# A change to a kernel

A Trainium2 kernel in Tile for eight cores. Each change is traced through the code before it is run; then its result is given, and at the end why.

## The inputs

From the reference program:

~~~python
D_MODEL = 2048
BATCH = 1
SEQ = 512
DEPTH = 1
CTX_LEN = 256
GRID_W = 64
D_MIX = D_MODEL
W_CONV = D_MIX // 2
W_LRU = D_MIX - W_CONV
N_CONV_GROUPS = 16
N_LRU_HEADS = 16
LRU_HEAD_DIM = W_LRU // N_LRU_HEADS
CONV_A_WIDTH = 3
CONV_A_LEFT = 1
CONV_B_WIDTH = 4
CONV_B_LEFT = 2
LRU_C = 8.0
N_DIR = 2
D_IN_PROJ = 4 * W_CONV + 2 * W_LRU
EPS = 1e-6
kernel_name = "hybrid_conv_rglru_parallel_heads_dit"
_drawn_inputs = setup_float32
def setup_float32(seed: int = 0) -> dict:
    key = jax.random.key(0)
    ks = jax.random.split(key, 20)
    f = jnp.float32
    nrm = lambda k, s, sc: jax.random.normal(k, s, f) * sc
    a0 = jax.random.uniform(ks[17], (DEPTH, N_DIR, W_LRU), f, 0.9, 0.999)
    s = a0 ** (1.0 / LRU_C)
    lru_lambda = jnp.log(s) - jnp.log1p(-s)
    return {
        "x": nrm(ks[0], (BATCH, SEQ, D_MODEL), 1.0),
        "c": nrm(ks[1], (BATCH, D_MODEL), 1.0),
        "ctx": nrm(ks[2], (BATCH, CTX_LEN, D_MODEL), 1.0),
        "c_ctx": nrm(ks[3], (D_MODEL,), 1.0),
        "norm_g": 1.0 + nrm(ks[4], (DEPTH, D_MODEL), 0.02),
        "w_ada": nrm(ks[5], (DEPTH, D_MODEL, 3 * D_MODEL), 0.5 * D_MODEL ** -0.5),
        "b_ada": nrm(ks[6], (DEPTH, 3 * D_MODEL), 0.02),
        "w_in": nrm(ks[7], (DEPTH, D_MODEL, D_IN_PROJ), D_MODEL ** -0.5),
        "w_conv_a": nrm(ks[8], (DEPTH, CONV_A_WIDTH, W_CONV), CONV_A_WIDTH ** -0.5),
        "w_conv_b": nrm(ks[9], (DEPTH, CONV_B_WIDTH, W_LRU), CONV_B_WIDTH ** -0.5),
        "b_conv_b": nrm(ks[10], (DEPTH, W_LRU), 0.02),
        "lru_wa": nrm(ks[11], (DEPTH, N_DIR, N_LRU_HEADS, LRU_HEAD_DIM, LRU_HEAD_DIM), LRU_HEAD_DIM ** -0.5),
        "lru_ba": nrm(ks[12], (DEPTH, N_DIR, W_LRU), 0.02),
        "lru_wx": nrm(ks[13], (DEPTH, N_DIR, N_LRU_HEADS, LRU_HEAD_DIM, LRU_HEAD_DIM), LRU_HEAD_DIM ** -0.5),
        "lru_bx": nrm(ks[14], (DEPTH, N_DIR, W_LRU), 0.02),
        "lru_lambda": lru_lambda,
        "w_out": nrm(ks[15], (DEPTH, D_MIX, D_MODEL), D_MIX ** -0.5),
        "final_g": 1.0 + nrm(ks[16], (D_MODEL,), 0.02),
    }
def setup_float32(seed=0):
    import zlib
    import numpy as np
    out = dict(_drawn_inputs(seed))
    spreads = {}
    factors = {'norm_g': 5.216,
     'lru_ba': 200.0,
     'lru_bx': 200.0,
     'final_g': 22.976,
     'ctx': 48.584,
     'c_ctx': 64.0,
     'b_conv_b': 64.0,
     'lru_lambda': 24.328,
     'w_conv_b': 7.345,
     'lru_wa': 8.0,
     'lru_wx': 8.0}
    for name, (base, spread) in spreads.items():
        noise = np.random.default_rng([zlib.crc32(name.encode()), seed]).standard_normal(out[name].shape)
        drawn = base * np.exp(spread * noise) if base else spread * noise
        out[name] = __import__('jax').numpy.asarray(drawn.astype(out[name].dtype))
    for name, factor in factors.items():
        out[name] = (out[name] * factor).astype(out[name].dtype)
    return out
def setup_inputs():
    return {k: jnp.asarray(v).astype(jnp.bfloat16) for k, v in setup_float32(0).items()}
~~~

## The kernel

This version passes the check below.

~~~python
import concourse.bass as bass
from concourse import mybir
from concourse.libnrt import CoreAddress, get_dma_mask_from_physical, logical_to_physical_core_id
from concourse.masks import make_identity
from concourse.replica_groups import get_cc_xor_peer_info
BF = mybir.dt.bfloat16
F32 = mybir.dt.float32
ACT = mybir.ActivationFunctionType
ALU = mybir.AluOpType
ALL = ("core_a", "core_b", "hbm")
COLS = ("hbm", "core_a", "core_b")
GROUPS = [list(range(8))]
EPS = 1e-6
POOL = [mybir.EngineType.Pool]
def input_shard_spec():
    return {
        "x": (None, None, "hbm"),
        "ctx": (None, None, "hbm"),
        "norm_g": (None, COLS),
        "w_in": (None, "hbm", None),
        "w_conv_a": (None, None, ALL),
        "w_conv_b": (None, None, ALL),
        "b_conv_b": (None, ALL),
        "lru_wa": (None, None, ALL, None, None),
        "lru_wx": (None, None, ALL, None, None),
        "lru_ba": (None, None, ALL),
        "lru_bx": (None, None, ALL),
        "lru_lambda": (None, None, ALL),
        "w_out": (None, None, COLS),
        "final_g": (COLS,),
    }
def physical(arm, rank):
    return logical_to_physical_core_id(arm.logical - arm.logical % 8 + rank, arm.node_id_4)
def kernel(tc, ins, outs):
    nc = tc.nc
    out = outs[0]
    with (
        tc.sbuf_pool(name="sb", bufs=1) as sb,
        tc.psum_pool(name="ps", bufs=1) as ps,
        tc.manual_schedule(),
    ):
        V, A, G, T = nc.vector, nc.scalar, nc.gpsimd, nc.tensor
        dma = nc.sync.dma_start
        def after(inst, other):
            tc.add_manual_dep(
                inst.ins, other.ins.name, mybir.DependencyInfo(mybir.DependencyClass.Sync, mybir.DependencyReason.DATA), reason="pace the loads"
            )
            return inst
        xt = [sb.tile([128, 1024], BF, name=f"xt{i}") for i in range(6)]
        crow = sb.tile([128, 2, 16], BF, name="crow")
        def xload(i):
            src = ins["x"][0, 128 * i : 128 * i + 128, :] if i < 4 else ins["ctx"][0, 128 * i - 512 : 128 * i - 384, :]
            return dma(out=xt[i][:], in_=src)
        wssf = sb.tile([128, 16, 2, 129], F32, name="wss")
        wss = wssf[:].bitcast(BF)
        rfinf = wssf[:].rearrange("p k s c -> p (k s) c")
        rfin = rfinf.bitcast(BF)
        rss = sb.tile([128, 6], F32, name="rss")
        allS = sb.tile([128, 8, 4], F32, name="allS")
        allH = sb.tile([128, 8, 4], F32, name="allH")
        rv_ = {s: sb.tile([128, 512], BF, name=f"rv{s}") for s in range(6)}
        rvc = sb.tile([128, 256], BF, name="rvc")
        rbias = sb.tile([128, 2], F32, name="rbias")
        yall = [sb.tile([128, 8, 512], BF, name="yall0"), sb.tile([128, 8, 512], BF, name="yall1")]
        G.memset(wssf[:, :, 0, 128:129], 0.0)
        prow = sb.tile([50, 128], BF, name="prow")
        lam = sb.tile([2, 128], BF, name="lam")
        xload(0)
        dma(out=xt[1][:, 0:512], in_=ins["x"][0, 128:256, 0:512])
        dma(out=crow[:, 0, :], in_=ins["c"][0, :].rearrange("(p k) -> p k", k=16))
        ident = sb.tile([128, 128], BF, name="ident")
        make_identity(nc, ident[:])
        G.dma_start(out=crow[:, 1, :], in_=ins["c_ctx"][:].rearrange("(p k) -> p k", k=16))
        G.dma_start(out=prow[0:2, :], in_=ins["norm_g"][0, :].rearrange("(j p) -> j p", p=128))
        dma(out=lam[:], in_=ins["lru_lambda"][0])
        dma(out=prow[2:50, :], in_=ins["b_ada"][0, :].rearrange("(j p) -> j p", p=128))
        prow2 = sb.tile([12, 128], BF, name="prow2")
        adav = ins["w_ada"][0, :, :].rearrange("(p k) c -> p k c", k=16)
        wgt = sb.tile([128, 16, 256], BF, name="wsc", tag="wgt")
        pidA = A.partition_id()
        colA = (pidA % 2) * 1024 + (pidA // 2) * 256
        for k0, k1 in ((0, 8), (8, 16)):
            A.dma_start(out=wgt[:, k0:k1, :], in_=adav[:, k0:k1, bass.ds(colA + 2048, 256)])
        pid = nc.sync.partition_id()
        jS = pid // 2
        colS = (pid % 2) * 1024 + jS * 256
        dma(out=xt[1][:, 512:1024], in_=ins["x"][0, 128:256, 512:1024])
        for i in range(2, 4):
            xload(i)
        win = [sb.tile([128, 8, 256], BF, name=f"win{s}", tag=f"win{s}") for s in range(6)]
        wv = ins["w_in"][0, :, :].rearrange("(k p) c -> p k c", p=128)
        def winload(s, k0=0, k1=8):
            return dma(out=win[s][:, k0:k1, :], in_=wv[:, k0:k1, bass.ds(jS * 256 + 1024 * s, 256)])
        winload(4, 0, 4)
        dma(out=prow2[0:2, :], in_=ins["lru_ba"][0])
        dma(out=prow2[2:4, :], in_=ins["lru_bx"][0])
        dma(out=prow2[4:7, :], in_=ins["w_conv_a"][0])
        dma(out=prow2[7:11, :], in_=ins["w_conv_b"][0])
        dma(out=prow2[11:12, :], in_=ins["b_conv_b"][:, :])
        pidV = V.partition_id()
        halfV = pidV % 2
        colV = halfV * 8 + (pidV // 2) * 2
        colX = (pidV // 2) * 256
        with tc.collective(
            replica_groups=GROUPS,
            shared_outs=[t[:] for t in (rss, allS, allH, rvc, rbias, *yall, *rv_.values(), wssf)],
            sems=20,
        ) as cc:
            def pair_send(dst, src, sem):
                for arm in tc.SwitchCoreId(POOL, n=128):
                    peer = get_cc_xor_peer_info(arm.logical, 1, node_id_4=arm.node_id_4)
                    cc.remote_dma(dst, src, remote_sem=cc.sems[sem], pid=peer.peer_pid, routing_id=peer.peer_routing_id, dma_engine_mask=peer.peer_dma_mask)
                cc.wait_inc(cc.sems[sem], 16, acquire=[dst])
            def allgather(dst, src, sem):
                inc = cc.remote_dma_broadcast_einops(dst, src, remote_sem=cc.sems[sem], repeat="R p f -> S p R f")
                cc.wait_inc(cc.sems[sem], inc, acquire=[dst])
            ones = sb.tile([128, 128], BF, name="ones")
            G.memset(ones[:], 1.0)
            eps = sb.tile([128, 1], F32, name="eps")
            G.memset(eps[:], EPS)
            mhalf = sb.tile([128, 6], F32, name="mhalf")
            G.memset(mhalf[:], -0.5)
            wbd = sb.tile([128, 2, 2, 128], BF, name="wbd")
            G.memset(wbd[:], 0.0)
            vl = sb.tile([128, 8, 67], BF, name="vl")
            vc = sb.tile([128, 259], BF, name="vc")
            G.memset(vl[:], 0.0)
            G.memset(vc[:], 0.0)
            tmask = sb.tile([12, 64], BF, name="tmask")
            G.memset(tmask[:], 1.0)
            for base, cm, st_ in ((-9, 1, 1), (72, -1, -1), (-7, 1, 0), (10, -1, 0)):
                G.affine_select(out=tmask[:], in_=tmask[:], pattern=[[st_, 64]], compare_op=ALU.is_ge, fill=0.0, base=base, channel_multiplier=cm)
            cu = sb.tile([128, 8, 66], BF, name="cu")
            G.memset(cu[:], 0.0)
            G.memset(wssf[:, :, 1, :], 0.0)
            junk = sb.tile([128, 1], F32, name="junk")
            sqa = sb.tile([128, 1024], BF, name="sqa")
            sqv = sb.tile([128, 1024], BF, name="sqv")
            ss = sb.tile([128, 6], F32, name="ss")
            rs = sb.tile([128, 6], F32, name="rs")
            def sumsq(i):
                if i not in (0, 1, 5):
                    return A.activation(sqa[:], xt[i][:], ACT.Square, accum_out=ss[:, i : i + 1])
                return V.scalar_tensor_tensor(sqv[:], xt[i][:], 1.0, xt[i][:], op0=ALU.mult, op1=ALU.mult, accum_out=ss[:, i : i + 1])
            def rstd(lo, hi):
                V.tensor_add(rs[:, lo:hi], ss[:, lo:hi], rss[:, lo:hi])
                V.tensor_scalar(rs[:, lo:hi], rs[:, lo:hi], 1.0 / 2048, EPS, op0=ALU.mult, op1=ALU.add)
                G.tensor_tensor(rs[:, lo:hi], rs[:, lo:hi], mhalf[:, lo:hi], op=ALU.pow)
            def bank(name, tag="B"):
                return ps.tile([128, 512], F32, name=name, tag=tag, bufs=4)
            warm = bank("warm")
            def spin(n):
                for _ in range(n):
                    T.matmul(warm[:].rearrange("p (a b) -> p a b", a=4), ident[:], ident[:].unsqueeze(1).broadcast_to([128, 4, 128]), start=True, stop=True)
            th = sb.tile([128, 2, 16], F32, name="th")
            sc2 = sb.tile([128, 16, 2], BF, name="sc2")
            ch = sb.tile([128, 2, 16], F32, name="ch")
            prm = sb.tile([128, 2], F32, name="prm")
            bad = sb.tile([128, 3, 2], F32, name="bad")
            b1 = sb.tile([128, 2], F32, name="b1")
            sp = sb.tile([128, 2], F32, name="sp")
            m4 = sb.tile([128, 2], F32, name="m4")
            p2 = sb.tile([128, 2], F32, name="p2")
            b1p = sb.tile([128, 2], F32, name="b1p")
            ppl = ps.tile([128, 52], BF, name="ppl", tag="B", bufs=4)
            ppr, plam = ppl[:, 0:50], ppl[:, 50:52]
            tpk = [ps.tile([128, 2, 512], BF, name=f"tpk{m}", tag="A", bufs=4) for m in range(4)]
            ms = sb.tile([128, 2, 2], F32, name="ms")
            msh = sb.tile([128, 2, 2], F32, name="msh")
            def ada(w, pa):
                for j in range(2):
                    for k in range(16):
                        last = T.matmul(pa[:, j, :], w[:, k, 128 * j : 128 * j + 128], sc2[:, k, :], start=(k == 0), stop=(k == 15))
                return last
            def xtrans(i):
                for k in range(8):
                    T.transpose(tpk[k // 2][:, k % 2, 128 * i : 128 * i + 128], xt[i][:, 128 * k : 128 * k + 128], ident[:])
            pa = [ps.tile([128, 2], F32, name=f"pa{j}", tag="B", bufs=4) for j in range(2)]
            pidT = T.partition_id()
            own = (pidT % 2) * 128
            oth = 128 - own
            colT = (pidT // 2) * 256
            spin(2)
            xtrans(0)
            spin(4)
            T.transpose(plam, lam[:], ident[0:2, 0:2])
            T.transpose(ppr, prow[:], ident[0:50, 0:50])
            A.activation(th[:], crow[:], ACT.Tanh, scale=0.5)
            A.activation(sp[:], plam, ACT.Softplus, scale=-1.0)
            A.activation(junk[:], eps[:], ACT.Tanh)
            sumsq(0)
            V.tensor_scalar(ch[:], crow[:], 0.5, None, op0=ALU.mult)
            for v in range(2):
                V.scalar_tensor_tensor(sc2[:, :, v], th[:, v, :], 1.0, ch[:, v, :], op0=ALU.add, op1=ALU.mult)
            V.tensor_copy(prm[:], ppr[:, 0:2])
            V.tensor_copy(bad[:], ppr[:, 2:50].rearrange("p (s q) -> p s q", s=3)[:, :, bass.ds(colV, 2)])
            V.tensor_scalar_add(b1[:], bad[:, 1, :], 1.0)
            V.tensor_mul(b1p[:], b1[:], prm[:])
            V.tensor_scalar_mul(m4[:], sp[:], -4.0)
            V.tensor_scalar_mul(p2[:], sp[:], 2.0)
            for k in range(16):
                if k == 8:
                    spin(5)
                for j in range(2):
                    lastpa = T.matmul(pa[j][:], wgt[:, k, 128 * j : 128 * j + 128], sc2[:, k, :], start=(k == 0), stop=(k == 15))
            A.activation(ms[:, 1, :], pa[1][:], ACT.Identity, scale=prm[:, 1:2], bias=b1p[:, 1:2])
            V.tensor_scalar(ms[:, 0, :], pa[0][:], b1[:, 0:1], prm[:, 0:1], op0=ALU.add, op1=ALU.mult)
            allgather(allS[:], ms[:].rearrange("p a b -> p (a b)"), 10)
            after(winload(4, 4, 8), lastpa)
            xload(4)
            xload(5)
            sumsq(1)
            for i in range(1, 4):
                xtrans(i)
            prq = sb.tile([128, 12], F32, name="prq")
            wt = sb.tile([128, 64], F32, name="wt")
            wtl = sb.tile([128, 2, 64], F32, name="wtl")
            hb = sb.tile([128, 4], F32, name="hb")
            wah = sb.tile([128, 3], F32, name="wah")
            dgb = sb.tile([128, 4, 128], BF, name="dgb")
            dga = sb.tile([128, 3, 128], BF, name="dga")
            wb = lambda j: prq[:, 7 + j : 8 + j]
            bcv = prq[:, 11:12]
            sumsq(2)
            sown = sb.tile([128, 4, 4], F32, name="sown")
            shown = sb.tile([128, 4, 4], F32, name="shown")
            half = lambda t: t[:].rearrange("p (j h) f -> p j h f", h=2)[:, :, bass.ds(halfV, 1), :].rearrange("p j h f -> p j (h f)")
            V.tensor_copy(sown[:], half(allS))
            sq3 = sumsq(3)
            pair_send(rss[:, 0:4], ss[:, 0:4], 0)
            scl = lambda t, k, v: t[:, k // 2, (k % 2) * 2 + v : (k % 2) * 2 + v + 1]
            hT = sb.tile([128, 8, 512], BF, name="hT")
            hT2 = sb.tile([128, 8, 512], BF, name="hT2")
            hTc = sb.tile([128, 8, 256], BF, name="hTc")
            for k in range(8):
                if k < 6:
                    V.tensor_scalar_mul(hT[:, k, :], tpk[k // 2][:, k % 2, :], scl(sown, k, 0))
                else:
                    A.activation(hT[:, k, :], tpk[k // 2][:, k % 2, :], ACT.Identity, scale=scl(sown, k, 0))
            def pmm(p, s, off, x, lo, n, last=True, ks=(0, 1, 2, 3, 4, 5, 6, 7), first=True):
                for k in ks:
                    T.matmul(p[:, 0:n], win[s][:, k, bass.ds(off, 128)], x[:, k, lo : lo + n], start=(first and k == ks[0]), stop=(k == ks[-1] and last))
            def fold(p, src, n=512):
                T.matmul(p[:, 0:n], ident[:], src, start=False, stop=True)
            def proj(s, off, x=None, last=True, **kw):
                p = bank(f"p{s}")
                pmm(p, s, off, hT2 if x is None else x, 0, 512, last, **kw)
                return p
            sn = {s: sb.tile([128, 512], BF, name=f"sn{s}") for s in range(6)}
            snc = sb.tile([128, 256], BF, name="snc")
            r8 = lambda ap: ap.rearrange("p (a b) -> p a b", a=8)
            after(dma(out=wss[:, 0:8, 0, 0:256], in_=adav[:, 0:8, bass.ds(colS, 256)]), sq3)
            dma(out=wss[:, 8:16, 0, 0:256], in_=adav[:, 8:16, bass.ds(colS, 256)])
            w5 = winload(5)
            pvp = proj(4, oth, hT, ks=(0, 1, 2, 3, 6, 4, 7, 5))
            ppr2 = ps.tile([128, 12], BF, name="ppr2", tag="B", bufs=4)
            T.transpose(ppr2[:], prow2[:], ident[0:12, 0:12])
            pwt = ps.tile([128, 64], F32, name="pwt", tag="B", bufs=4)
            T.matmul(pwt[:], prow2[:], tmask[:], start=True, stop=True)
            rstd(0, 4)
            V.tensor_copy(prq[:], ppr2[:])
            V.tensor_copy(wt[:], pwt[:])
            V.tensor_scalar_mul(hb[:], prq[:, 0:4], 0.5)
            V.tensor_scalar_mul(wah[:], prq[:, 4:7], 0.5)
            sumsq(4)
            ev4 = A.activation(sn[4][:], pvp[:], ACT.Identity)
            pair_send(rv_[4][:], sn[4][:], 2)
            dR = sb.tile([128, 6, 128], BF, name="dR")
            for i in range(4):
                V.tensor_scalar_mul(dR[:, i, :], ident[:], rs[:, i : i + 1])
            after(w5, sumsq(5))
            for j in range(2):
                G.tensor_scalar(dgb[:, j, :], ident[:], wb(j), None, op0=ALU.mult)
            pair_send(rss[:, 4:6], ss[:, 4:6], 1)
            for j in range(2, 4):
                G.tensor_scalar(dgb[:, j, :], ident[:], wb(j), None, op0=ALU.mult)
            tpc = [ps.tile([128, 4, 256], BF, name=f"tpc{m}", tag="A", bufs=4) for m in range(2)]
            for i in range(2):
                for k in range(8):
                    T.transpose(tpc[k // 4][:, k % 4, 128 * i : 128 * i + 128], xt[4 + i][:, 128 * k : 128 * k + 128], ident[:])
            pvo = bank("pvo")
            pmm(pvo, 4, own, hT, 0, 512, last=False, ks=(0, 1, 2, 3))
            pR = bank("pR", "A")
            T.matmul(pR[:], ones[:], dR[:, 0:4, :].rearrange("p a b -> p (a b)"), start=True, stop=True)
            pmm(pvo, 4, own, hT, 0, 512, last=False, ks=(4, 5, 6, 7), first=False)
            Rb = sb.tile([128, 768], BF, name="Rb")
            for k in range(4):
                V.tensor_scalar_mul(hTc[:, k, :], tpc[0][:, k, :], scl(sown, k, 1))
                A.activation(hTc[:, 4 + k, :], tpc[1][:, k, :], ACT.Identity, scale=scl(sown, 4 + k, 1))
                if k == 1:
                    A.activation(Rb[:, 0:512], pR[:], ACT.Identity)
            for k in range(4):
                V.tensor_mul(hT2[:, k, :], hT[:, k, :], Rb[:, 0:512])
                if k == 1:
                    rstd(4, 6)
            pah = ps.tile([128, 2, 2], F32, name="pah", tag="A", bufs=4)
            ada(wss[:, :, 0, :], pah)
            for j in range(2):
                lastmod = V.tensor_scalar(msh[:, j, :], pah[:, j, :], bad[:, 0, j : j + 1], None, op0=ALU.add)
            allgather(allH[:], msh[:].rearrange("p a b -> p (a b)"), 11)
            after(winload(3, 0, 4), lastmod)
            G.tensor_mul(hT2[:, 7, :], hT[:, 7, :], Rb[:, 0:512])
            fold(pvo, rv_[4][:])
            for i in (4, 5):
                V.tensor_scalar_mul(dR[:, i, :], ident[:], rs[:, i : i + 1])
            pcx = bank("pcx", "A")
            pmm(pcx, 4, oth, hTc, 0, 256)
            after(winload(3, 4, 8), A.activation(snc[:], pcx[:, 0:256], ACT.Identity))
            for h in range(2):
                for w, nm in enumerate(("lru_wa", "lru_wx")):
                    dma(out=wbd[64 * h : 64 * h + 64, :, w, 64 * h : 64 * h + 64], in_=ins[nm][0, :, h].rearrange("d i j -> i d j"))
            pair_send(rvc[:], snc[:], 5)
            pcv = bank("pcv", "A")
            pmm(pcv, 4, own, hTc, 0, 256)
            for k in (4, 5):
                V.tensor_mul(hT2[:, k, :], hT[:, k, :], Rb[:, 0:512])
            pRc = bank("pRc", "A")
            T.matmul(pRc[:, 0:256], ones[:], dR[:, 4:6, :].rearrange("p a b -> p (a b)"), start=True, stop=True)
            V.tensor_copy(shown[:], half(allH))
            shb = sb.tile([128, 8, 2], BF, name="shb")
            V.tensor_copy(shb[:].rearrange("p a v -> p (a v)"), shown[:].rearrange("p a b -> p (a b)"))
            def shift(k):
                if k in (4, 5, 6, 7):
                    A.activation(hT2[:, k, :], hT2[:, k, :], ACT.Identity, bias=scl(shown, k, 0))
                else:
                    (G if k == 3 else V).tensor_scalar(hT2[:, k, :], hT2[:, k, :], scl(shown, k, 0), None, op0=ALU.add)
            pbias = ps.tile([128, 2, 2], F32, name="pbias", tag="A", bufs=4)
            for m in range(2):
                for k in range(8):
                    T.matmul(pbias[:, m, :], win[4][:, k, 128 * m : 128 * m + 128], shb[:, k, :], start=(k == 0), stop=(k == 7))
            bsb = sb.tile([128, 2, 2], F32, name="bsb")
            V.tensor_mul(hT2[:, 6, :], hT[:, 6, :], Rb[:, 0:512])
            vcf = sb.tile([128, 256], F32, name="vcf")
            shift(0)
            shift(4)
            A.activation(Rb[:, 512:768], pRc[:, 0:256], ACT.Identity)
            shift(1)
            shift(3)
            V.tensor_copy(bsb[:, 1, :], pbias[:, bass.ds(1 - halfV, 1), :].rearrange("p a b -> p (a b)"))
            bcp = V.tensor_copy(bsb[:, 0, :], pbias[:, bass.ds(halfV, 1), :].rearrange("p a b -> p (a b)"))
            pair_send(rbias[:], bsb[:, 1, :], 4)
            shift(5)
            V.tensor_tensor(vl[:, :, 2:66], r8(pvo[:]), r8(Rb[:, 0:512]), op=ALU.mult)
            V.tensor_add(vcf[:], pcv[:, 0:256], rvc[:])
            btot = sb.tile([128, 2], F32, name="btot")
            V.tensor_add(btot[:], bsb[:, 0, :], rbias[:])
            V.tensor_mul(vc[:, 2:258], vcf[:], Rb[:, 512:768])
            V.tensor_scalar(wtl[:, 0, :], wt[:], btot[:, 0:1], bcv, op0=ALU.mult, op1=ALU.add)
            shift(6)
            shift(7)
            shift(2)
            for j in range(3):
                G.tensor_scalar(dga[:, j, :], ident[:], wah[:, j : j + 1], None, op0=ALU.mult)
            wgt = sb.tile([128, 16, 256], BF, name="wgt", tag="wgt")
            after(dma(out=wgt[:], in_=adav[:, :, bass.ds(colS + 4096, 256)]), bcp)
            pqp = bank("pqp")
            pmm(pqp, 5, oth, hT2, 0, 512, last=False, ks=(0, 4, 1, 5))
            pcl = bank("pcl", "A")
            for j in range(4):
                T.matmul(r8(pcl[:]), dgb[:, j, :], vl[:, :, j : j + 64], start=(j == 0), stop=(j == 3))
            pcc = bank("pcc", "A")
            for j in range(4):
                T.matmul(pcc[:, 0:256], dgb[:, j, :], vc[:, j : j + 256], start=(j == 0), stop=(j == 3))
            pmm(pqp, 5, oth, hT2, 0, 512, last=False, ks=(6, 2, 3), first=False)
            xb = sb.tile([128, 1024], BF, name="xb")
            V.tensor_tensor(r8(xb[:, 256:768]), r8(pcl[:]), wtl[:, 0, :].unsqueeze(1).broadcast_to([128, 8, 64]), op=ALU.add)
            V.tensor_scalar(wtl[:, 1, :], wt[:], btot[:, 1:2], bcv, op0=ALU.mult, op1=ALU.add)
            V.tensor_scalar(xb[:, 0:256], pcc[:, 0:256], wtl[:, 1, 32:33], None, op0=ALU.add)
            V.tensor_add(xb[:, 0:2], pcc[:, 0:2], wtl[:, 1, 0:2])
            V.tensor_add(xb[:, 254:256], pcc[:, 254:256], wtl[:, 1, 62:64])
            G.tensor_copy(xb[:, 768:1024], xb[:, 0:256])
            tg = [[sb.tile([128, 768], F32, name=f"tg{d}{w}") for w in range(2)] for d in range(2)]
            def gates(lat, d):
                lo_x, n = (256, 512) if lat else (0, 256)
                for w in range(2):
                    pg = bank("pg", "A")
                    T.matmul(pg[:, 0:n], wbd[:, d, w, :], xb[:, lo_x : lo_x + n], start=True, stop=True)
                    lo = (256 if d == 0 else 0) if lat else (0 if d == 0 else 512)
                    A.activation(tg[d][w][:, lo : lo + n], pg[:, 0:n], ACT.Tanh, scale=0.5, bias=hb[:, 2 * w + d : 2 * w + d + 1])
            gates(True, 0)
            pmm(pqp, 5, oth, hT2, 0, 512, ks=(7,), first=False)
            gates(False, 0)
            ev5 = V.tensor_copy(sn[5][:], pqp[:])
            pair_send(rv_[5][:], sn[5][:], 3)
            wout = sb.tile([128, 16, 256], BF, name="wout")
            wov = ins["w_out"][0, :, :].rearrange("(q p) c -> p q c", p=128)
            after(dma(out=wout[:, 8:16, :], in_=wov[:, 8:16, :]), ev5)
            dma(out=wout[:, 0:8, :], in_=wov[:, 0:8, :])
            for i in (1, 2, 0):
                winload(i)
            fgb = sb.tile([128, 256], BF, name="fgb")
            dma(out=fgb[:], in_=ins["final_g"][:].partition_broadcast(128))
            qn = sb.tile([128, 512], F32, name="qn")
            tq = sb.tile([128, 512], F32, name="tq")
            qs = sb.tile([128, 512], BF, name="qs")
            av = [sb.tile([128, 768], F32, name=f"av{d}") for d in range(2)]
            tau = [sb.tile([128, 768], F32, name=f"tau{d}") for d in range(2)]
            st = [sb.tile([128, 768], BF, name=f"st{d}") for d in range(2)]
            bv = [sb.tile([128, 768], BF, name=f"bv{d}") for d in range(2)]
            ix = [sb.tile([128, 768], BF, name=f"ix{d}") for d in range(2)]
            hv = [sb.tile([128, 768], BF, name=f"hv{d}") for d in range(2)]
            def decay(d):
                A.activation(av[d][:], tg[d][0][:], ACT.Exp, scale=m4[:, d : d + 1], bias=m4[:, d : d + 1])
                A.activation(tau[d][:], tg[d][0][:], ACT.Tanh, scale=p2[:, d : d + 1], bias=p2[:, d : d + 1])
                V.scalar_tensor_tensor(ix[d][:], tg[d][1][:], 1.0, xb[:, 256 * d : 256 * d + 768], op0=ALU.add, op1=ALU.mult)
                V.scalar_tensor_tensor(ix[d][:], av[d][:], 1.0, ix[d][:], op0=ALU.add, op1=ALU.mult)
            def drive(d):
                (G if d else V).tensor_mul(bv[d][:], ix[d][:], st[d][:])
            def scan(d):
                o = slice(None) if d == 0 else slice(None, None, -1)
                V.tensor_tensor_scan(hv[d][:, o], av[d][:, o], bv[d][:, o], 0.0, op0=ALU.mult, op1=ALU.add)
            gcol = sb.tile([128, 2], F32, name="gcol")
            dg = sb.tile([128, 2, 128], BF, name="dg")
            gtb = sb.tile([128, 256], BF, name="gtb")
            tgg = sb.tile([128, 512], F32, name="tgg")
            gs = sb.tile([128, 512], F32, name="gs")
            cs = sb.tile([128, 512], BF, name="cs")
            yb = sb.tile([128, 512], BF, name="yb")
            def gate_fold(lo, hi):
                for q in range(lo, hi):
                    G.tensor_mul(wout[:, q, :], wout[:, q, :], gtb[:])
            decay(0)
            pqo = proj(5, own)
            pgc = ps.tile([128, 2], F32, name="pgc", tag="B", bufs=4)
            for j in range(2):
                for k in range(16):
                    T.matmul(pgc[:, j : j + 1], wgt[:, k, 128 * j : 128 * j + 128], sc2[:, k, 0:1], start=(k == 0), stop=(k == 15))
            V.tensor_add(gcol[:], pgc[:], bad[:, 2, :])
            for j in range(2):
                V.tensor_scalar_mul(dg[:, j, :], ident[:], gcol[:, j : j + 1])
            gates(True, 1)
            gates(False, 1)
            pgp = bank("pgp")
            pmm(pgp, 3, oth, hT2, 0, 512, last=False, ks=(0, 1))
            pgr = ps.tile([128, 256], F32, name="pgr", tag="A", bufs=4)
            T.matmul(pgr[:], ones[:], dg[:].rearrange("p a b -> p (a b)"), start=True, stop=True)
            V.tensor_copy(gtb[:], pgr[:])
            V.tensor_add(qn[:], pqo[:], rv_[5][:])
            pmm(pgp, 3, oth, hT2, 0, 512, ks=(2, 3, 4, 5, 6, 7), first=False)
            decay(1)
            V.tensor_copy(sn[3][:], pgp[:])
            gate_fold(8, 13)
            pair_send(rv_[3][:], sn[3][:], 6)
            for d in range(2):
                A.activation(st[d][:], tau[d][:], ACT.Sqrt, scale=0.0625)
            gate_fold(13, 16)
            drive(1)
            A.activation(tq[:], qn[:], ACT.Tanh, scale=0.5)
            pcp = proj(1, oth)
            A.activation(sn[1][:], pcp[:], ACT.Identity)
            pair_send(rv_[1][:], sn[1][:], 7)
            pup = proj(2, oth)
            A.activation(sn[2][:], pup[:], ACT.Identity)
            pair_send(rv_[2][:], sn[2][:], 8)
            pbp = proj(0, oth)
            A.activation(sn[0][:], pbp[:], ACT.Identity)
            pair_send(rv_[0][:], sn[0][:], 9)
            pgo = proj(3, own)
            drive(0)
            scan(0)
            scan(1)
            gsum = sb.tile([128, 512], F32, name="gsum")
            V.scalar_tensor_tensor(qs[:], tq[:], 1.0, qn[:], op0=ALU.add, op1=ALU.mult)
            V.tensor_add(yb[:], hv[0][:, 256:768], hv[1][:, 0:512])
            V.tensor_mul(yb[:], yb[:], qs[:])
            pco_ = proj(1, own)
            hs = lambda t: slice(256 * t, 256 * t + 256)
            allgather(yall[1][:], yb[:], 12)
            V.tensor_add(gsum[:], pgo[:], rv_[3][:])
            A.activation(tgg[:], gsum[:], ACT.Tanh, scale=0.5)
            A.activation(junk[:], eps[:], ACT.Sqrt)
            V.tensor_add(cs[:], pco_[:], rv_[1][:])
            gate_fold(0, 8)
            V.scalar_tensor_tensor(gs[:], tgg[:], 1.0, gsum[:], op0=ALU.add, op1=ALU.mult)
            r4 = lambda ap: ap.rearrange("p (a b) -> p a b", a=4)
            ya = [sb.tile([128, 256], BF, name=f"ya{t}") for t in range(2)]
            bg = sb.tile([128, 512], BF, name="bg")
            su = sb.tile([128, 512], F32, name="su")
            sbb = sb.tile([128, 512], F32, name="sbb")
            for t in range(2):
                puo = bank("puo")
                pmm(puo, 2, own, hT2, 256 * t, 256)
                pbo = bank("pbo")
                pmm(pbo, 0, own, hT2, 256 * t, 256)
                ct = cu[:, 4 * t : 4 * t + 4, :]
                V.tensor_add(su[:, hs(t)], puo[:, 0:256], rv_[2][:, hs(t)])
                V.tensor_tensor(ct[:, :, 1:65], r4(su[:, hs(t)]), r4(cs[:, hs(t)]), op=ALU.mult)
                pz = bank("pz")
                for j in range(3):
                    T.matmul(r4(pz[:, 0:256]), dga[:, j, :], ct[:, :, j : j + 64], start=(j == 0), stop=(j == 2))
                V.tensor_add(sbb[:, hs(t)], pbo[:, 0:256], rv_[0][:, hs(t)])
                V.tensor_mul(bg[:, hs(t)], sbb[:, hs(t)], gs[:, hs(t)])
                V.tensor_mul(ya[t][:], pz[:, 0:256], bg[:, hs(t)])
                allgather(yall[0][:, :, hs(t)], ya[t][:], 13 + t)
            osbf = sb.tile([128, 4, 129], F32, name="osb")
            osb = osbf[:].bitcast(BF)
            sqo = sb.tile([128, 256], BF, name="sqo")
            po = [ps.tile([128, 256], F32, name=f"po{i}", tag="A", bufs=4) for i in range(4)]
            def out_b(i):
                if i == 3:
                    T.matmul(po[i][:], ident[:], xt[i][:, bass.ds(colT, 256)], start=True, stop=False)
                for r in range(8):
                    T.matmul(po[i][:], yall[1][:, r, 128 * i : 128 * i + 128], wout[:, 8 + r, :], start=(i < 3 and r == 0), stop=False)
            def out_a(i):
                for r in range(8):
                    T.matmul(po[i][:], yall[0][:, r, 128 * i : 128 * i + 128], wout[:, r, :], start=False, stop=(r == 7))
            xo = [sb.tile([128, 256], F32, name=f"xo{i}") for i in range(3)]
            tot = sb.tile([128, 4], F32, name="tot")
            fin = [sb.tile([128, 8, 256], BF, name=f"fin{i}", tag=f"win{(4, 5, 3, 1)[i]}") for i in range(4)]
            def ship(i):
                res = po[i]
                if i < 3:
                    res = xo[i]
                    V.tensor_add(res[:], po[i][:], xt[i][:, bass.ds(colX, 256)])
                A.activation(sqo[:], res[:], ACT.Square, accum_out=osbf[:, i, 128:129])
                V.tensor_mul(osb[:, i, 0:256], res[:], fgb[:])
                for arm in tc.SwitchCoreId(POOL, n=128):
                    me = arm.logical % 8
                    dst = physical(arm, 0)
                    addr = CoreAddress.from_physical(dst)
                    slot = (me % 2) * 4 + me // 2
                    cc.remote_dma(
                        rfinf[:, 8 * i + slot, :],
                        osbf[:, i, :],
                        remote_sem=cc.sems[15 + i],
                        pid=addr.pnc,
                        routing_id=addr.rid,
                        dma_engine_mask=get_dma_mask_from_physical(physical(arm, me), dst),
                    )
                    if me == 0:
                        total = sum(bin(get_dma_mask_from_physical(physical(arm, r), dst)).count("1") for r in range(8))
                        cc.wait_inc(cc.sems[15 + i], total, acquire=[rfinf[:, 8 * i : 8 * i + 8, :]])
            def finish(i, between=None):
                V.tensor_reduce(
                    tot[:, i : i + 1], rfinf[:, 8 * i : 8 * i + 8, 128:129].rearrange("p a b -> p (a b)"), axis=mybir.AxisListType.X, op=ALU.add
                )
                A.activation(tot[:, i : i + 1], tot[:, i : i + 1], ACT.Sqrt, scale=1.0 / 2048, bias=eps[:])
                V.reciprocal(tot[:, i : i + 1], tot[:, i : i + 1])
                n = 4 if i == 3 else 2
                w = 8 // n
                for e in range(n):
                    V.tensor_scalar_mul(fin[i][:, w * e : w * e + w, :], rfin[:, 8 * i + w * e : 8 * i + w * e + w, 0:256], tot[:, i : i + 1])
                    dma(out=out[0, 128 * i : 128 * i + 128, 256 * w * e : 256 * w * e + 256 * w], in_=fin[i][:, w * e : w * e + w, :].rearrange("p a b -> p (a b)"))
                    if e == 0 and between is not None:
                        ship(between)
            out_b(0)
            out_b(1)
            out_a(0)
            ship(0)
            out_a(1)
            ship(1)
            out_b(2)
            out_a(2)
            ship(2)
            out_b(3)
            out_a(3)
            finish(0, 3)
            finish(1)
            finish(2)
            finish(3)
~~~

## The check

Each version is built for the chip and then run in the instruction-level simulator with its race detector on. The run must end, and the outputs must be finite and agree with the reference within bounds. A version can fail by a data race, a semaphore race, a deadlock, NaN or inf, wrong values, a read of memory that it has not written, or a refusal by the build. The simulator fills memory that was never written with NaN and refuses most reads of bytes that still belong to an earlier tile. Tile gives a tile its slot at its first write; tiles of one tag take their slots in the order in which the code first writes them, while other ready work may be reordered; a deadlock over slots is found when the kernel is built.

## Change 1, to the kernel above

~~~diff
--- before.py
+++ after.py
@@ -51,7 +51,7 @@
         def xload(i):
             src = ins["x"][0, 128 * i : 128 * i + 128, :] if i < 4 else ins["ctx"][0, 128 * i - 512 : 128 * i - 384, :]
             return dma(out=xt[i][:], in_=src)
-        wssf = sb.tile([128, 16, 2, 129], F32, name="wss")
+        wssf = sb.tile([128, 16, 2, 130], F32, name="wss")
         wss = wssf[:].bitcast(BF)
         rfinf = wssf[:].rearrange("p k s c -> p (k s) c")
         rfin = rfinf.bitcast(BF)
@@ -62,7 +62,7 @@
         rvc = sb.tile([128, 256], BF, name="rvc")
         rbias = sb.tile([128, 2], F32, name="rbias")
         yall = [sb.tile([128, 8, 512], BF, name="yall0"), sb.tile([128, 8, 512], BF, name="yall1")]
-        G.memset(wssf[:, :, 0, 128:129], 0.0)
+        G.memset(wssf[:, :, 0, 128:130], 0.0)
         prow = sb.tile([50, 128], BF, name="prow")
         lam = sb.tile([2, 128], BF, name="lam")
         xload(0)
@@ -132,6 +132,8 @@
                 G.affine_select(out=tmask[:], in_=tmask[:], pattern=[[st_, 64]], compare_op=ALU.is_ge, fill=0.0, base=base, channel_multiplier=cm)
             cu = sb.tile([128, 8, 66], BF, name="cu")
             G.memset(cu[:], 0.0)
+            osbf = sb.tile([128, 4, 130], F32, name="osb")
+            G.memset(osbf[:, :, 128:130], 0.0)
             G.memset(wssf[:, :, 1, :], 0.0)
             junk = sb.tile([128, 1], F32, name="junk")
             sqa = sb.tile([128, 1024], BF, name="sqa")
@@ -226,14 +228,12 @@
             shown = sb.tile([128, 4, 4], F32, name="shown")
             half = lambda t: t[:].rearrange("p (j h) f -> p j h f", h=2)[:, :, bass.ds(halfV, 1), :].rearrange("p j h f -> p j (h f)")
             V.tensor_copy(sown[:], half(allS))
-            sq3 = sumsq(3)
-            pair_send(rss[:, 0:4], ss[:, 0:4], 0)
             scl = lambda t, k, v: t[:, k // 2, (k % 2) * 2 + v : (k % 2) * 2 + v + 1]
             hT = sb.tile([128, 8, 512], BF, name="hT")
             hT2 = sb.tile([128, 8, 512], BF, name="hT2")
             hTc = sb.tile([128, 8, 256], BF, name="hTc")
             for k in range(8):
-                if k < 6:
+                if k < 5:
                     V.tensor_scalar_mul(hT[:, k, :], tpk[k // 2][:, k % 2, :], scl(sown, k, 0))
                 else:
                     A.activation(hT[:, k, :], tpk[k // 2][:, k % 2, :], ACT.Identity, scale=scl(sown, k, 0))
@@ -249,22 +249,24 @@
             sn = {s: sb.tile([128, 512], BF, name=f"sn{s}") for s in range(6)}
             snc = sb.tile([128, 256], BF, name="snc")
             r8 = lambda ap: ap.rearrange("p (a b) -> p a b", a=8)
+            sq3 = sumsq(3)
+            pair_send(rss[:, 0:4], ss[:, 0:4], 0)
             after(dma(out=wss[:, 0:8, 0, 0:256], in_=adav[:, 0:8, bass.ds(colS, 256)]), sq3)
             dma(out=wss[:, 8:16, 0, 0:256], in_=adav[:, 8:16, bass.ds(colS, 256)])
             w5 = winload(5)
-            pvp = proj(4, oth, hT, ks=(0, 1, 2, 3, 6, 4, 7, 5))
+            pvp = proj(4, oth, hT, ks=(0, 5, 1, 2, 6, 3, 7, 4))
             ppr2 = ps.tile([128, 12], BF, name="ppr2", tag="B", bufs=4)
             T.transpose(ppr2[:], prow2[:], ident[0:12, 0:12])
             pwt = ps.tile([128, 64], F32, name="pwt", tag="B", bufs=4)
             T.matmul(pwt[:], prow2[:], tmask[:], start=True, stop=True)
-            rstd(0, 4)
             V.tensor_copy(prq[:], ppr2[:])
             V.tensor_copy(wt[:], pwt[:])
             V.tensor_scalar_mul(hb[:], prq[:, 0:4], 0.5)
             V.tensor_scalar_mul(wah[:], prq[:, 4:7], 0.5)
-            sumsq(4)
+            rstd(0, 4)
             ev4 = A.activation(sn[4][:], pvp[:], ACT.Identity)
             pair_send(rv_[4][:], sn[4][:], 2)
+            sumsq(4)
             dR = sb.tile([128, 6, 128], BF, name="dR")
             for i in range(4):
                 V.tensor_scalar_mul(dR[:, i, :], ident[:], rs[:, i : i + 1])
@@ -279,10 +281,9 @@
                 for k in range(8):
                     T.transpose(tpc[k // 4][:, k % 4, 128 * i : 128 * i + 128], xt[4 + i][:, 128 * k : 128 * k + 128], ident[:])
             pvo = bank("pvo")
-            pmm(pvo, 4, own, hT, 0, 512, last=False, ks=(0, 1, 2, 3))
+            pmm(pvo, 4, own, hT, 0, 512, last=False)
             pR = bank("pR", "A")
             T.matmul(pR[:], ones[:], dR[:, 0:4, :].rearrange("p a b -> p (a b)"), start=True, stop=True)
-            pmm(pvo, 4, own, hT, 0, 512, last=False, ks=(4, 5, 6, 7), first=False)
             Rb = sb.tile([128, 768], BF, name="Rb")
             for k in range(4):
                 V.tensor_scalar_mul(hTc[:, k, :], tpc[0][:, k, :], scl(sown, k, 1))
@@ -384,10 +385,10 @@
             pair_send(rv_[5][:], sn[5][:], 3)
             wout = sb.tile([128, 16, 256], BF, name="wout")
             wov = ins["w_out"][0, :, :].rearrange("(q p) c -> p q c", p=128)
-            after(dma(out=wout[:, 8:16, :], in_=wov[:, 8:16, :]), ev5)
-            dma(out=wout[:, 0:8, :], in_=wov[:, 0:8, :])
+            dma(out=wout[:, 8:16, :], in_=wov[:, 8:16, :])
             for i in (1, 2, 0):
                 winload(i)
+            dma(out=wout[:, 0:8, :], in_=wov[:, 0:8, :])
             fgb = sb.tile([128, 256], BF, name="fgb")
             dma(out=fgb[:], in_=ins["final_g"][:].partition_broadcast(128))
             qn = sb.tile([128, 512], F32, name="qn")
@@ -421,6 +422,7 @@
                     G.tensor_mul(wout[:, q, :], wout[:, q, :], gtb[:])
             decay(0)
             pqo = proj(5, own)
+            gates(True, 1)
             pgc = ps.tile([128, 2], F32, name="pgc", tag="B", bufs=4)
             for j in range(2):
                 for k in range(16):
@@ -428,15 +430,14 @@
             V.tensor_add(gcol[:], pgc[:], bad[:, 2, :])
             for j in range(2):
                 V.tensor_scalar_mul(dg[:, j, :], ident[:], gcol[:, j : j + 1])
-            gates(True, 1)
             gates(False, 1)
             pgp = bank("pgp")
-            pmm(pgp, 3, oth, hT2, 0, 512, last=False, ks=(0, 1))
+            pmm(pgp, 3, oth, hT2, 0, 512, last=False, ks=(0, 1, 2))
             pgr = ps.tile([128, 256], F32, name="pgr", tag="A", bufs=4)
             T.matmul(pgr[:], ones[:], dg[:].rearrange("p a b -> p (a b)"), start=True, stop=True)
             V.tensor_copy(gtb[:], pgr[:])
             V.tensor_add(qn[:], pqo[:], rv_[5][:])
-            pmm(pgp, 3, oth, hT2, 0, 512, ks=(2, 3, 4, 5, 6, 7), first=False)
+            pmm(pgp, 3, oth, hT2, 0, 512, ks=(3, 4, 5, 6, 7), first=False)
             decay(1)
             V.tensor_copy(sn[3][:], pgp[:])
             gate_fold(8, 13)
@@ -492,28 +493,36 @@
                 V.tensor_mul(bg[:, hs(t)], sbb[:, hs(t)], gs[:, hs(t)])
                 V.tensor_mul(ya[t][:], pz[:, 0:256], bg[:, hs(t)])
                 allgather(yall[0][:, :, hs(t)], ya[t][:], 13 + t)
-            osbf = sb.tile([128, 4, 129], F32, name="osb")
             osb = osbf[:].bitcast(BF)
             sqo = sb.tile([128, 256], BF, name="sqo")
-            po = [ps.tile([128, 256], F32, name=f"po{i}", tag="A", bufs=4) for i in range(4)]
+            po = [ps.tile([128, 256], F32, name=f"po{i}", tag="A", bufs=4) for i in range(3)]
+            ph = [ps.tile([128, 128], F32, name=f"ph{e}", tag=("A", "B")[e], bufs=4) for e in range(2)]
             def out_b(i):
-                if i == 3:
-                    T.matmul(po[i][:], ident[:], xt[i][:, bass.ds(colT, 256)], start=True, stop=False)
-                for r in range(8):
-                    T.matmul(po[i][:], yall[1][:, r, 128 * i : 128 * i + 128], wout[:, 8 + r, :], start=(i < 3 and r == 0), stop=False)
+                if i < 3:
+                    for r in range(8):
+                        T.matmul(po[i][:], yall[1][:, r, 128 * i : 128 * i + 128], wout[:, 8 + r, :], start=(r == 0), stop=False)
             def out_a(i):
-                for r in range(8):
-                    T.matmul(po[i][:], yall[0][:, r, 128 * i : 128 * i + 128], wout[:, r, :], start=False, stop=(r == 7))
+                if i < 3:
+                    for r in range(8):
+                        T.matmul(po[i][:], yall[0][:, r, 128 * i : 128 * i + 128], wout[:, r, :], start=False, stop=(r == 7))
+                    return
+                for e in range(2):
+                    T.matmul(ph[e][:], ident[:], xt[i][:, bass.ds(colT + 128 * e, 128)], start=True, stop=False)
+                    for b in (1, 0):
+                        for r in range(8):
+                            T.matmul(ph[e][:], yall[b][:, r, 128 * i : 128 * i + 128], wout[:, 8 * b + r, 128 * e : 128 * e + 128], start=False, stop=(b == 0 and r == 7))
             xo = [sb.tile([128, 256], F32, name=f"xo{i}") for i in range(3)]
             tot = sb.tile([128, 4], F32, name="tot")
             fin = [sb.tile([128, 8, 256], BF, name=f"fin{i}", tag=f"win{(4, 5, 3, 1)[i]}") for i in range(4)]
             def ship(i):
-                res = po[i]
                 if i < 3:
-                    res = xo[i]
-                    V.tensor_add(res[:], po[i][:], xt[i][:, bass.ds(colX, 256)])
-                A.activation(sqo[:], res[:], ACT.Square, accum_out=osbf[:, i, 128:129])
-                V.tensor_mul(osb[:, i, 0:256], res[:], fgb[:])
+                    V.tensor_add(xo[i][:], po[i][:], xt[i][:, bass.ds(colX, 256)])
+                    A.activation(sqo[:], xo[i][:], ACT.Square, accum_out=osbf[:, i, 128:129])
+                    V.tensor_mul(osb[:, i, 0:256], xo[i][:], fgb[:])
+                else:
+                    for e in range(2):
+                        A.activation(sqo[:, 128 * e : 128 * e + 128], ph[e][:], ACT.Square, accum_out=osbf[:, i, 128 + e : 129 + e])
+                        V.tensor_mul(osb[:, i, 128 * e : 128 * e + 128], ph[e][:], fgb[:, 128 * e : 128 * e + 128])
                 for arm in tc.SwitchCoreId(POOL, n=128):
                     me = arm.logical % 8
                     dst = physical(arm, 0)
@@ -530,19 +539,17 @@
                     if me == 0:
                         total = sum(bin(get_dma_mask_from_physical(physical(arm, r), dst)).count("1") for r in range(8))
                         cc.wait_inc(cc.sems[15 + i], total, acquire=[rfinf[:, 8 * i : 8 * i + 8, :]])
-            def finish(i, between=None):
+            def total(i):
                 V.tensor_reduce(
-                    tot[:, i : i + 1], rfinf[:, 8 * i : 8 * i + 8, 128:129].rearrange("p a b -> p (a b)"), axis=mybir.AxisListType.X, op=ALU.add
+                    tot[:, i : i + 1], rfinf[:, 8 * i : 8 * i + 8, 128 : 130 if i == 3 else 129].rearrange("p a b -> p a b"), axis=mybir.AxisListType.XY, op=ALU.add
                 )
                 A.activation(tot[:, i : i + 1], tot[:, i : i + 1], ACT.Sqrt, scale=1.0 / 2048, bias=eps[:])
+            def inverse(i):
                 V.reciprocal(tot[:, i : i + 1], tot[:, i : i + 1])
-                n = 4 if i == 3 else 2
+            def store(i, e, n=2):
                 w = 8 // n
-                for e in range(n):
-                    V.tensor_scalar_mul(fin[i][:, w * e : w * e + w, :], rfin[:, 8 * i + w * e : 8 * i + w * e + w, 0:256], tot[:, i : i + 1])
-                    dma(out=out[0, 128 * i : 128 * i + 128, 256 * w * e : 256 * w * e + 256 * w], in_=fin[i][:, w * e : w * e + w, :].rearrange("p a b -> p (a b)"))
-                    if e == 0 and between is not None:
-                        ship(between)
+                V.tensor_scalar_mul(fin[i][:, w * e : w * e + w, :], rfin[:, 8 * i + w * e : 8 * i + w * e + w, 0:256], tot[:, i : i + 1])
+                dma(out=out[0, 128 * i : 128 * i + 128, 256 * w * e : 256 * w * e + 256 * w], in_=fin[i][:, w * e : w * e + w, :].rearrange("p a b -> p (a b)"))
             out_b(0)
             out_b(1)
             out_a(0)
@@ -551,10 +558,22 @@
             ship(1)
             out_b(2)
             out_a(2)
+            total(0)
             ship(2)
-            out_b(3)
+            inverse(0)
+            store(0, 0)
             out_a(3)
-            finish(0, 3)
-            finish(1)
-            finish(2)
-            finish(3)
+            ship(3)
+            total(1)
+            store(0, 1)
+            inverse(1)
+            store(1, 0)
+            total(2)
+            store(1, 1)
+            inverse(2)
+            store(2, 0)
+            store(2, 1)
+            total(3)
+            inverse(3)
+            for e in range(4):
+                store(3, e, 4)
~~~

### Trace

1. Hunks in diff order.
 - `wssf` rows grow from 129 to 130 F32, and the early memset covers 128:130.
 - `osbf` is created early at `[128, 4, 130]`, with a Pool memset of columns 128:130.
 - `sumsq(3)` and `pair_send(rss[:, 0:4], …, 0)` move below the hT evictions; k = 5 goes from Vector to Scalar.
 - The pvp `ks` order changes; `rstd(0, 4)` moves after the prq/wt/hb/wah ops; `sumsq(4)` moves after ev4.
 - pvo becomes one eight-k run before pR.
 - The first wout load loses `after(…, ev5)`; the second moves behind the win loads.
 - `gates(True, 1)` moves ahead of pgc; the pgp split moves from 2 to 3.
 - `po[3]` becomes `ph[0]` (tag A) and `ph[1]` (tag B), each `[128, 128]`; ship(3) works in halves.
 - `finish` becomes `total`, `inverse` and `store`, with a new tail order and axis XY.

2. Width 130: does every view agree? `rfinf` is `[128, 32, 130]`, its bf16 view is 260 wide, and the weight DMAs write bf16 0:256 = F32 0:128. ada reads w[:, k, 0:256]. The shipped pair is `rfinf[:, 8*i+slot, :]` and `osbf[:, i, :]`, both `[128, 130]`, 520 bytes per partition. Rows run to 8·3+7 = 31. Shapes match.

3. Is all 520 bytes of osbf written before the send? For i = 0..2, `osb[:, i, 0:256]` fills F32 0:128, accum_out fills 128, and the memset gives 129 zero. For i = 3, bf16 0:128 and 128:256 fill 0:128, and accum_out goes to 128 and 129. No byte is missing.

4. On cores other than 0, nothing arrives in rfinf, yet `total` reads it. Even rows (s = 0) have 128:130 zeroed by `G.memset(wssf[:, :, 0, 128:130], 0.0)`; odd rows are zeroed by `G.memset(wssf[:, :, 1, :], 0.0)`. Data columns hold w_ada or zero. The sum is 0, and Sqrt with bias eps gives 1e-3, so the reciprocal is finite. The widened memset is what closes this for i = 3.

5. May a peer's ship land on core 0 while wss is still read? ada's matmuls feed pah, then msh, then allgather 11. A peer's ship depends on hT2, hence on `shown`, hence on core 0's msh. Both memsets are earlier on Pool than the pow whose `rs` Vector reads for dR, ahead of msh. The order is carried by data.

6. The moved `sumsq(3)`. Scalar now runs hT k = 5, 6, 7, then sumsq(3), ev4, sumsq(4). Pool runs allgather 10, pair_send 0, pow, pair_send 2, dgb 0–1, pair_send 1. pair_send 0 needs ss 0..3, and sumsq(3) needs only xt[3] after evictions that need allS (sem 10, earlier on Pool). Vector runs evictions 0..4, the prq copies (needing ppr2 behind pvp on Tensor), then rstd. pvp needs hT 0..7 and win[4], none of which needs rstd. No loop. Peers run the same order, so each send is reached on both.

7. SP: the wss DMA waits for sq3, and `after(w5, sumsq(5))` holds w5. sumsq(5) on Vector follows dR, which needs pow, which needs rss. Loads these need (xt, prow2, win[4]) stand earlier on SP. No cycle. `sq3` is still assigned before its use.

8. PSUM reads of tpk[2]: k = 4 is on Vector and k = 5 is now on Scalar, in one 2 KiB bank. The Trainium skill's PSUM page says two engines reading one bank and quadrant at once collide. Is anything ordering them? Both read the same tile, and Tile's bank tracking serializes any same-bank pair of two engines within a tensor, reads included; k = 5 waits for k = 4. This costs time but is no race. Can that wait loop? Vector's k = 4 depends on sown and the transposes only. The Scalar ops behind k = 5 are needed by no earlier Vector op: sumsq(3) feeds rstd, after k = 4. Closed.

9. pvp order (0,5,1,2,6,3,7,4): each k occurs once, start at 0, stop at 4. pvo's default ks starts at 0, `last=False`, and fold stops it. pgp: (0,1,2) then (3..7). All groups are complete.

10. A-tag slots: tpk0..3, then tpc0, tpc1, pR, pah. tpc0/1 need hT k = 0..3, pR needs k = 4, 5, pah needs k = 6, 7. All are issued before. pvo moving whole ahead of pR leaves each tag's order unchanged.

11. wout without `after`: the tile has its own name and no predecessor in a slot, so only its readers order with it: gate_fold and the out matmuls follow its DMA by tracked accesses. win 1, 2, 0 are first writes. gate_fold(0, 8) waits for the later DMA, which waits on nothing downstream.

12. `gates(True, 1)` before pgc: it needs xb and wbd, both written earlier, and writes tg[1]. pg takes tag A, pgc tag B; the sequence within each tag is unchanged. The Tensor engine waits for A slots held by earlier pg tiles, freed by Tanh on Scalar ahead of decay(0). Fine.

13. ph: the A order is po0, po1, po2, ph0; exactly four, earlier pg/pgr tiles being consumed. B ends puo, pbo, pz, puo, pbo, pz, ph1; ph1 takes the slot four back, pz of t = 0, freed by ya[0]. For e = 0: the identity matmul has start=True, then b = 1 with wout 8..15, then b = 0 with wout 0..7, stop at r = 7. For e = 1: columns 128..255, another bank. `colT + 128*e` reaches at most 768+128, plus 128 = 1024, inside xt[3]. Only one PSUM input enters each Vector multiply.

14. Names: `total = sum(…)` inside ship makes a name local to ship; `total(0)` in the outer body still finds the function. po has three entries; out_b(3) is no longer called, and out_a(3) returns only for i < 3. No index 3 into po remains.

15. Tail: Vector order is ship(0), ship(1), total(0), ship(2), inverse(0), store(0,0), ship(3), total(1), … On core 0, total(0) waits for Pool's sem 15, which needs every core's ship(0). Those need only allgathered data already sent. Pool then reaches ship(1), whose Vector work precedes total(0). Sem 16 needs ship(1), sem 17 ship(2), sem 18 ship(3), all issued before the matching total. Scalar's Sqrt(0) precedes Square(2), which needs xo[2] after reduce(0) on Vector; inverse(0) comes later. No circle. Stores: i = 0, 1, 2 each get e = 0, 1; i = 3 gets four quarters. All output is written.

16. The reduce: input `[128, 8, 1]` or `[128, 8, 2]`, axis XY, output `[128, 1]` F32. XY over both free dims gives one value per partition; for i = 3 it sums 16 partial sums, the correct row total. The Trainium skill does not say how XY is checked, so a small build risk stays.

17. Space: wss grows by 128 bytes and osbf by 16; the named tiles come to roughly 198 KiB of about 208. It fits.

18. No fault was found. The riskiest new access is the reduce of 128:130 on receiving and non-receiving cores, closed by `G.memset(wssf[:, :, 0, 128:130], 0.0)`, the memset of the odd rows and the `acquire` of the eight rows. Next is the tpk[2] pair, closed by same-tile bank ordering. The forecast is that the version will pass.

Verdict before the run: it passes the check (chance of passing: 87 in 100).

### Result

The version passed the check.

## Why change 1 passed

A near version read memory that it had not written, or went out of bounds:

~~~text
concourse.bass_interp.WorkerFailure: Worker process crashed during simulation: 1 (exit code 1), 2 (exit code 1), 3 (exit code 1), 4 (exit code 1), 5 (exit code 1), 6 (exit code 1), 7 (exit code 1), 8 (exit code 1)
Worker 1 raised RuntimeError: Attempt to read data for sbuf tensor osb_2135 (id: 124) accessed memory that's partially uninitialized
(The other workers' errors are in this exception's `raised`, and on stderr.)
~~~

From that version to this one:

~~~diff
--- before.py
+++ after.py
@@ -133,4 +133,6 @@
             cu = sb.tile([128, 8, 66], BF, name="cu")
             G.memset(cu[:], 0.0)
+            osbf = sb.tile([128, 4, 130], F32, name="osb")
+            G.memset(osbf[:, :, 128:130], 0.0)
             G.memset(wssf[:, :, 1, :], 0.0)
             junk = sb.tile([128, 1], F32, name="junk")
@@ -492,5 +494,4 @@
                 V.tensor_mul(ya[t][:], pz[:, 0:256], bg[:, hs(t)])
                 allgather(yall[0][:, :, hs(t)], ya[t][:], 13 + t)
-            osbf = sb.tile([128, 4, 130], F32, name="osb")
             osb = osbf[:].bitcast(BF)
             sqo = sb.tile([128, 256], BF, name="sqo")
~~~

The version holds because every byte that leaves in a ship is written first. The place most easily broken is `osbf`, widened to `[128, 4, 130]`. `ship` sends `osbf[:, i, :]`, all 130 F32 columns. For i below 3, `osb[:, i, 0:256]` fills F32 columns 0:128 and `accum_out=osbf[:, i, 128:129]` fills column 128. Only `G.memset(osbf[:, :, 128:130], 0.0)` writes column 129. For i = 3 both sum columns get an `accum_out`.

The near version has the same width but creates `osbf` late and has no memset. Its run stopped with "sbuf tensor osb_2135 ... accessed memory that's partially uninitialized". The message does not name the instruction. The only instruction in the code that reads this tile is the `cc.remote_dma` of `osbf[:, i, :]` in `ship`; for i below 3 its source is four bytes per partition short, and `ship(0)` comes first. The kernel before the change shipped 129 columns, all written.

The rule, that a read by a `cc.remote_dma` or a reduce must find every byte written, comes from the message and the check's text. On the receiving side, `G.memset(wssf[:, :, 0, 128:130], 0.0)` and the memset of the odd rows give the reduce written bytes on cores that receive nothing.

On a chip. No chip run of this version is shown, and a pass in the simulator leaves that open.

The trace in hindsight. The forecast was right. Step 3 decided it: it split the 130 columns and found that "the memset gives 129 zero", which the near run confirms. Step 18 ranked the reduce over `rfinf` as riskiest, but the failing tensor next door was `osb`; the line it cited for the receivers is still needed.

Recounted: last row index 8·3+7 = 31 of 32 rows, 520 bytes per row, 768+128+128 = 1024, growth 128 and 16 bytes, a total near 198 KiB, sixteen partial sums. Step 8's bank pair and step 15's order held in the run; in step 15 it is the reader of the acquired rows that waits, since `cc.wait_inc` holds no engine.

Step 16's doubt about axis XY is settled for the build and simulator.

To carry over. When a change widens a staging tile that a remote DMA sends whole, list for each trip which columns each writer fills, and find the line that writes the added column on the trips whose compute does not.
